# A change to a kernel

A Trainium2 kernel in Tile. Each change is traced through the code before it is run; then its result is given, and at the end why.

## The inputs

From the reference program:

~~~python
D_MODEL = 1024
BATCH = 1
SEQ = 2048
DEPTH = 1
CTX_LEN = 256
GRID_W = 64
D_FOURIER = 512
N_FOURIER_GROUPS = 4
FOURIER_GROUP = D_FOURIER // N_FOURIER_GROUPS
D_RET = 512
N_RET_HEADS = 4
RET_HEAD_DIM = D_RET // N_RET_HEADS
D_MIX = D_FOURIER + D_RET
IN_SPLITS = (D_FOURIER, 2 * D_FOURIER, 2 * D_FOURIER + D_RET,
             2 * D_FOURIER + 2 * D_RET, 2 * D_FOURIER + 3 * D_RET)
D_IN = 2 * D_FOURIER + 4 * D_RET
RET_CHUNK = 128
ROPE_BASE = 10000.0
QK_SCALE = RET_HEAD_DIM ** -0.5
EPS = 1e-6
kernel_name = "hymba_fnet_retnet_prefix_dit_block"
_drawn_inputs = setup_inputs
def setup_inputs(seed: int = 0) -> dict:
    key = jax.random.key(seed)
    ks = jax.random.split(key, 16)
    n = jax.random.normal
    base_gamma = 1.0 - 2.0 ** (-5.0 - np.arange(N_RET_HEADS, dtype=np.float32))
    base_logit = jnp.asarray(np.log(base_gamma / (1.0 - base_gamma)), jnp.float32)
    return {
        "x": n(ks[0], (BATCH, SEQ, D_MODEL), jnp.float32),
        "c": n(ks[1], (BATCH, D_MODEL), jnp.float32),
        "ctx": n(ks[2], (BATCH, CTX_LEN, D_MODEL), jnp.float32),
        "c_ctx": n(ks[3], (D_MODEL,), jnp.float32),
        "w_ada": n(ks[4], (DEPTH, D_MODEL, 3 * D_MODEL), jnp.float32) * (0.5 * D_MODEL ** -0.5),
        "b_ada": n(ks[5], (DEPTH, 3 * D_MODEL), jnp.float32) * 0.01,
        "g_pre": 1.0 + 0.02 * n(ks[6], (DEPTH, D_MODEL), jnp.float32),
        "g_post": 1.0 + 0.02 * n(ks[7], (DEPTH, D_MODEL), jnp.float32),
        "w_in": n(ks[8], (DEPTH, D_MODEL, D_IN), jnp.float32) * D_MODEL ** -0.5,
        "w_fourier": n(ks[9], (DEPTH, N_FOURIER_GROUPS, FOURIER_GROUP, FOURIER_GROUP), jnp.float32) * FOURIER_GROUP ** -0.5,
        "decay_logit": base_logit[None, None, :] + 0.05 * n(ks[10], (DEPTH, 2, N_RET_HEADS), jnp.float32),
        "ret_gn_gain": 1.0 + 0.02 * n(ks[11], (DEPTH, D_RET), jnp.float32),
        "w_out": n(ks[12], (DEPTH, D_MIX, D_MODEL), jnp.float32) * D_MIX ** -0.5,
    }
def setup_inputs(seed=0):
    import zlib
    import numpy as np
    out = dict(_drawn_inputs(seed))
    spreads = {}
    factors = {'b_ada': 4.183, 'g_pre': 5.489, 'g_post': 8.0, 'ret_gn_gain': 8.0}
    for name, (base, spread) in spreads.items():
        noise = np.random.default_rng([zlib.crc32(name.encode()), seed]).standard_normal(out[name].shape)
        drawn = base * np.exp(spread * noise) if base else spread * noise
        out[name] = __import__('jax').numpy.asarray(drawn.astype(out[name].dtype))
    for name, factor in factors.items():
        out[name] = (out[name] * factor).astype(out[name].dtype)
    return out
~~~

## The kernel

This version passes the check below. Parts that the changes do not touch are left out, as marked.

~~~python
import math
from contextlib import ExitStack
import numpy as np
import concourse.bass as bass
import concourse.tile as tile
from concourse import mybir
from concourse._compat import with_exitstack
F32 = mybir.dt.float32
F32R = mybir.dt.float32r
AF = mybir.ActivationFunctionType
ALU = mybir.AluOpType
P = 128
DM = 1024
SEQ = 2048
CTX = 256
KT = DM // P
NH = 4
# ... lines 18 to 23 stand in the diff
@with_exitstack
def hymba_kernel(ctx: ExitStack, tc: tile.TileContext, a: dict, out: bass.AP):
    nc = tc.nc
    cst = ctx.enter_context(tc.tile_pool(name="cst", bufs=1))
    units = ctx.enter_context(tc.tile_pool(name="units", bufs=20))
    w4 = ctx.enter_context(tc.tile_pool(name="w4", bufs=4))
    w2 = ctx.enter_context(tc.tile_pool(name="w2", bufs=16))
    w1 = ctx.enter_context(tc.tile_pool(name="w1", bufs=2))
    st2 = ctx.enter_context(tc.tile_pool(name="st2", bufs=3))
    sml = ctx.enter_context(tc.tile_pool(name="sml", bufs=3))
    psp = ctx.enter_context(tc.tile_pool(name="psp", bufs=8, space=bass.MemoryType.PSUM))
    drm = ctx.enter_context(tc.tile_pool(name="drm", bufs=1, space=bass.MemoryType.DRAM))
    def unit(shape, dt, name):
        return units.tile(shape, dt, tag="unit", name=name)
    def wk(shape, name, dt=F32):
        return w2.tile(shape, dt, tag="w2", name=name)
    def ps(name, shape=(P, 512)):
        return psp.tile(list(shape), F32, tag="ps", name=name)
# ... lines 42 to 64 left out
    def x_load_t(t):
        xt = unit([P, KT, 256], F32, f"xtx{t}")
        nc.sync.dma_start(out=xt, in_=a["xT"][t])
        x_tiles[t] = xt
    def x_load_k(t):
        xks = []
        for b in range(2):
            xks.append(w4.tile([P, DM], F32, tag="w4", name="xk"))
# ... lines 73 to 83 left out
    def x_norm_rows(xt, rstd):
        pr = prs[0] = ps("pr", (P, 256))
        for b in range(2):
            nc.tensor.transpose(pr[:, b * P:(b + 1) * P],
                                rstd[:, b:b + 1].to_broadcast([P, P]), ident)
    def x_norm_mul(xt, rstd):
        pr = prs.pop(0)
        nc.vector.tensor_tensor(out=xt, in0=xt, in1=pr.unsqueeze(1).to_broadcast([P, KT, 256]),
                                op=ALU.mult)
    def mod(xt, kt, which, on_act=False):
# ... lines 94 to 99 left out
    def h_split(xt, nm, part=None, hl=None):
        if hl is None:
            hl = (unit([P, KT, 256], F32R, "hhi" + nm), unit([P, KT, 256], F32R, "hlo" + nm))
        ks = slice(None) if part is None else part
# ... lines 104 to 106 left out
    def w_units(nm):
        return [unit([P, 2, 2, 512], F32R, f"{nm}{u}") for u in range(4)]
    def w_split(wu, kt, raw, gain=None, eng=nc.vector, part=(0, 1)):
        hi, lo = wu[kt // 2][:, 0, kt % 2, :], wu[kt // 2][:, 1, kt % 2, :]
        if 0 in part:
            if gain is None:
                nc.scalar.copy(hi, raw)
            else:
                nc.scalar.activation(hi, raw, AF.Copy, scale=gain)
        if 1 not in part:
            return
        if gain is None:
            eng.tensor_tensor(out=lo, in0=raw, in1=hi.bitcast(F32), op=ALU.subtract)
        else:
            nc.vector.scalar_tensor_tensor(out=lo, in0=raw, scalar=gain, in1=hi.bitcast(F32),
                                           op0=ALU.mult, op1=ALU.subtract)
    def load_w(nm, src, col, gains=None):
        wu = w_units(nm)
        raws = {}
        def load(u):
            raws[u] = w4.tile([P, 2, 512], F32, tag="w4", name="wraw")
            nc.sync.dma_start(out=raws[u], in_=src[u * 256:(u + 1) * 256, col:col + 512]
                              .rearrange("(k p) n -> p k n", p=P))
        def split(u):
            raw = raws.pop(u)
            for j in range(2):
                kt = 2 * u + j
                w_split(wu, kt, raw[:, j, :], None if gains is None else gains[kt])
# ... lines 135 to 140 left out
    def proj_kt(o, hi, lo, tok, wu, kt, first, last):
        whi, wlo = wu[kt // 2][:, 0, kt % 2, :], wu[kt // 2][:, 1, kt % 2, :]
        mm(o, hi[:, kt, tok], whi, start=first, stop=False)
        mm(o, hi[:, kt, tok], wlo, start=False, stop=False)
        mm(o, lo[:, kt, tok], whi, start=False, stop=last)
    def proj(o, hi, lo, tok, wu):
        for kt in range(KT):
            proj_kt(o, hi, lo, tok, wu, kt, kt == 0, kt == KT - 1)
# ... lines 149 to 171 left out
    def kv_products(kf, kb, v):
        pf, pb = ps("pkvf"), ps("pkvb")
# ... lines 174 to 177 left out
    def scan(dst, prev, add, off):
        for h in range(NH):
            part = add(h) if callable(add) else add[:, h * P:(h + 1) * P]
            nc.vector.scalar_tensor_tensor(
                out=dst[:, h, :], in0=prev[:, h, :], scalar=CD[:, off + h:off + h + 1],
                in1=part, op0=ALU.mult, op1=ALU.add)
    def kv_operands(kr, v):
# ... lines 185 to 188 left out
        for j in range(2):
            hs = slice(2 * j, 2 * j + 2)
            hi, lo = (wk([P, 2, 2, P], n, F32R) for n in ("vhi", "vlo"))
# ... lines 192 to 197 left out
            lo_of(lo, t, hi)
            vs.append((hi, lo))
        return ks, vs
    def kv_both(ks, vs):
        pkv = [ps("pkv") for _ in range(2)]
        for h in range(NH):
            dst = pkv[h // 2][:, h % 2 * 256:h % 2 * 256 + 256]
            hi, lo = (t[:, h % 2] for t in vs[h // 2])
            mm(dst, ks[0][:, h, :], hi, start=True, stop=False)
            mm(dst, ks[0][:, h, :], lo, start=False, stop=False)
# ... lines 208 to 213 left out
    gp_ = nc.gpsimd
# ... lines 215 to 221 left out
    xt0 = [unit([P, KT, 256], F32, f"xt0{i}") for i in range(2)]
# ... lines 223 to 225 left out
    def x0_sq(i, q, on_dve=False):
        if q == 0:
            sq0[i] = unit([P, KT, 256], F32, "sq")
# ... lines 229 to 236 left out
    def x0_sum(i, n=1):
        p1 = ps("pss", (P, 2))
# ... lines 239 to 247 left out
    def x0_rows(rstd):
        pr = ps("pr", (P, 256))
        for b in range(2):
            nc.tensor.transpose(pr[:, b * P:(b + 1) * P],
                                rstd[:, b:b + 1].to_broadcast([P, P]), ident)
        rb.append(pr)
# ... lines 254 to 259 left out
    def load_ada(kt):
        ada[kt] = unit([P, 2, KT, P], F32, "ada")
        nc.sync.dma_start(out=ada[kt], in_=a["ada_ss"][kt])
    def load_raw(kt, behind=None):
        raws[kt] = w4.tile([P, 2, 512], F32, tag="w4", name="wraw")
        if behind is not None:
            nc.gpsimd.tensor_copy(raws[kt][:, 0, 0:1], behind)
        nc.sync.dma_start(out=raws[kt], in_=a["w_in"][kt * P:(kt + 1) * P, 1536:2560]
# ... lines 268 to 273 left out
    def ada_rows(kt):
        pg = ps("pga", (P, 2 * P))
# ... lines 276 to 282 left out
    def ada_cols(kt):
        pm = ps("pm", (P, 2, 2))
        rows, m = arows.pop(kt), m_all[kt]
# ... lines 286 to 291 left out
    def w_hi(kt, js=(0, 1)):
# ... lines 293 to 295 left out
    def w_lo(kt, eng, js=(0, 1)):
        raw = raws[kt]
        for j in js:
            wu = (wk_u, wv_u)[j]
            hi, lo = wu[kt // 2][:, 0, kt % 2, :], wu[kt // 2][:, 1, kt % 2, :]
            eng.tensor_tensor(out=lo, in0=raw[:, j, :], in1=hi.bitcast(F32), op=ALU.subtract)
# ... lines 302 to 311 left out
    def mod_lo(i, kt):
        z, sh = xt0[i][:, kt, :], m_all[kt][:, 1 - i, 0:1]
        hi, lo = hl0[i][0][:, kt, :].bitcast(F32), hl0[i][1][:, kt, :]
        nc.vector.scalar_tensor_tensor(out=lo, in0=z, scalar=sh, in1=hi, op0=ALU.add,
                                       op1=ALU.subtract)
    def first_mm(i, kt, js=(0, 1)):
        hi, lo = hl0[i]
        for wu, acc in [((wk_u, pk), (wv_u, pv))[j] for j in js]:
            for b in range(2):
                proj_kt(acc[2 * i + b], hi, lo, slice(b * P, (b + 1) * P), wu, kt,
# ... lines 322 to 333 left out
    def log_decay():
# ... lines 335 to 339 left out
        gp_.tensor_tensor(out=z, in0=z, in1=e, op=ALU.mult)
        gp_.tensor_tensor(out=z2, in0=z, in1=z, op=ALU.mult)
        gp_.memset(hp, 1.0 / 15.0)
        for d in (13, 11, 9, 7, 5, 3, 1):
            gp_.tensor_tensor(out=hp, in0=hp, in1=z2, op=ALU.mult)
            gp_.tensor_scalar(out=hp, in0=hp, scalar1=1.0 / d, scalar2=None, op0=ALU.add)
    def log_decay_2():
        gp_.tensor_tensor(out=hp, in0=hp, in1=z, op=ALU.mult)
        gp_.tensor_scalar(out=hp, in0=hp, scalar1=-2.0, scalar2=None, op0=ALU.mult)
        gp_.tensor_scalar(out=lg, in0=dl, scalar1=0.0, scalar2=None, op0=ALU.min)
        gp_.tensor_tensor(out=lg, in0=lg, in1=hp, op=ALU.add)
        gp_.tensor_scalar(out=CD, in0=lg, scalar1=float(P), scalar2=None, op0=ALU.mult)
        for d, i, g, b in ((KF, 0, 0, 0.0), (KB, 1, 1, 0.0), (QF, 2, 0, LNQ), (QB, 3, 1, LNQ)):
            gp_.tensor_scalar(out=d, in0=lg[:, g * NH:(g + 1) * NH], scalar1=cidx[:, i:i + 1],
                              scalar2=b, op0=ALU.mult, op1=ALU.add)
    def silu_c():
        nc.vector.memset(csil32, 0.0)
        nc.scalar.activation(csil, c_col.rearrange("p (v k) -> p v k", v=2), AF.Exp, scale=-1.0)
        nc.vector.tensor_scalar(out=csil, in0=csil, scalar1=1.0, scalar2=None, op0=ALU.add)
        nc.vector.reciprocal(csil, csil)
        tt(csil, csil, c_col.rearrange("p (v k) -> p v k", v=2), ALU.mult)
        nc.vector.tensor_copy(csil32[:, :, 0:2], csil.rearrange("p v k -> p k v"))
    wk_u, wv_u = w_units("wk"), w_units("wv")
    hl0 = [[unit([P, KT, 256], F32R, f"h{n}{i}") for n in ("hi", "lo")] for i in range(2)]
    def keep_warm(n):
        pd = ps("pd", (P, P))
        for _ in range(n):
# ... lines 367 to 373 stand in the diff
    def h_store(t, xt):
        nc.sync.dma_start(out=d_h[t], in_=xt)
    def x_prep(t):
        xt, rstd = x_tiles.pop(t)
        x_norm_rows(xt, rstd)
        x_norm_mul(xt, rstd)
        for kt in range(KT):
            mod(xt, kt, 0)
        h_store(t, xt)
        hls[t] = h_split(xt, f"x{t}")
        if t in d_hl:
            for i in range(2):
                nc.sync.dma_start(out=d_hl[t][:, i], in_=hls[t][i].bitcast(F32))
    def x_tile(t):
        x_load_t(t)
        x_stats(t, x_load_k(t))
    state = {"Sf": None, "Sb": None}
# ... lines 391 to 407 left out
    def kv_tail1(c, kr, v, kf, kb):
        pt = ps("pkT")
# ... lines 410 to 425 left out
    bg = []
    FB = [(0, 8), (4, 12), (2, 10), (6, 14), (1, 9), (5, 13), (3, 11), (7, 15)]
    hraw, hcs = {}, {}
    def h_raw(t):
        hraw[t] = []
        for c in FB[t]:
            n = slice(c % 2 * P, c % 2 * P + P)
            for r in range(2):
                hr = wk([P, 4, P], f"hr{t}")
                nc.sync.dma_start(out=hr, in_=d_h[c // 2][:, 4 * r:4 * r + 4, n])
                hraw[t].append(hr)
# ... lines 437 to 439 left out
    def h_comb(t):
        a11, a12, a21, a22 = hraw.pop(t)
        A = hcs[t] = {}
        s1, s2 = wk([P, 4, P], "hs1"), wk([P, 4, P], "hs2")
        for n in ("A11", "A12", "S2"):
            A[n] = w4.tile([P, 2, 4, P], F32R, tag="w4", name=n)
        for n in ("S1", "S3"):
            u = unit([P, 2, 2, 4, P], F32R, n)
            A[n], A["A22" if n == "S1" else "S4"] = u[:, 0], u[:, 1]
        hl_split(A["A11"], a11)
        hl_split(A["A12"], a12)
        tt(s1, a21, a22, ALU.add)
        tt(s2, s1, a11, ALU.subtract)
        hl_split(A["S2"], s2)
        hl_split(A["S1"], s1)
        hl_split(A["A22"], a22)
        tt(a21, a11, a21, ALU.subtract)
        hl_split(A["S3"], a21)
        tt(a12, a12, s2, ALU.subtract)
        hl_split(A["S4"], a12)
    Bw = {}
    def b_load(r, g, i):
        raw = w4.tile([P, 2, 512], F32, tag="w4", name="braw")
        row = (4 * r + 2 * i) * P
        nc.sync.dma_start(out=raw, in_=a["w_in"][row:row + 256, 512 * g:512 * g + 512]
                          .rearrange("(k p) n -> p k n", p=P))
        return raw
    def b_split(n, i, raw):
        if i == 0:
            Bw[n] = [unit([P, 2, 2, 512], F32R, f"{n}{j}") for j in range(2)]
        hl_split(Bw[n][i], raw)
    def less(x, n, i):
        for j in range(2):
            tt(x, x, Bw[n][i][:, j].bitcast(F32), ALU.subtract)
    def b_plain(n, r, g):
        for i in range(2):
            b_split(n, i, b_load(r, g, i))
    def b_T1():
        for i in range(2):
# ... lines 479 to 490 stand in the diff
            x = b_load(1, 0, i)
            less(x, "T2", i)
            b_split("T4", i, x)
    def kr_of(p1, c):
        return rotary(p1, cs_load(c))
    d_dec = drm.tile([P, 3, NH, P], F32, name="d_dec")
    def decay_tables():
        idx = wk([P, 4, P], "idx")
        nc.sync.dma_start(out=idx, in_=a["idx"])
        tabs_ = [wk([P, NH, P], n) for n in ("D", "QFt", "QBt", "E")]
        for h in range(NH):
            lf, lb = lg[:, h:h + 1], lg[:, NH + h:NH + h + 1]
            for t, i, d, b in zip(tabs_, (0, 2, 3, 1), (lf, lf, lb, lb), (lnq, lnq, lnq, 0.0)):
                nc.scalar.activation(t[:, h, :], idx[:, i, :], AF.Exp, scale=d, bias=b)
        nc.gpsimd.tensor_tensor(out=tabs_[0], in0=tabs_[0], in1=tabs_[3], op=ALU.mult)
        for i in range(3):
            nc.sync.dma_start(out=d_dec[:, i], in_=tabs_[i])
# ... lines 508 to 512 left out
    def rg_of(p3, c):
        rg = wk([P, 512], "rg")
        nc.scalar.activation(rg, p3, AF.Silu)
        nc.sync.dma_start(out=d_rg[c], in_=rg)
    ckv, xk2 = [], []
    pend = []
    def first_tile():
        hi, lo = hl0[1]
        accs(2, pv)
        for b in range(2):
            proj(pv[2 + b], hi, lo, slice(b * P, (b + 1) * P), wv_u)
        for j in range(KT):
            w_split(wr_u, j, wr_raw[j], eng=gp_ if j in (1, 3) else nc.vector,
                    part=(0, 1) if j > 1 else (1,))
            if j in (0, 1, 3, 4):
# ... lines 528 to 532 left out
                else:
                    ckv.append(kv)
# ... lines 535 to 540 left out
        xk2.append(x_load_k(2))
        p3 = ps("pr")
        def gate(b, kts):
            for kt in kts:
                proj_kt(p3, hi, lo, slice(b * P, (b + 1) * P), wr_u, kt, kt == 0, kt == KT - 1)
# ... lines 546 to 550 left out
        xt = x_tiles.pop(1)[0]
        for kt in range(KT):
# ... lines 553 to 557 left out
        rg_of(p3, 0)
        pend[:] = [(0, *krv[0], *ops)]
        p3 = ps("pr")
        gate(1, range(KT))
        kv_tail1(*pend[0])
        kv_tail2(*pend[0])
        rg_of(p3, 1)
        pend[:] = [(1, *krv[1], *kv_operands(*krv[1]))]
    rb, pk, pv = [], [], []
    C, X = slice(1, 2), slice(0, 1)
    def accs(n, acc):
        acc += [ps(f"p0{len(acc)}") for _ in range(n)]
# ... lines 570 to 577 left out
    with tc.manual_schedule(engines={ENG.PE, ENG.DVE, ENG.Activation, ENG.Pool, ENG.SP}):
        pd = ps("pd", (P, P))
        for _ in range(6):
# ... lines 581 to 621 left out
        for kt in range(1, KT + 1):
# ... lines 623 to 644 left out
            if kt == KT - 3:
                x_load_t(1)
                wr_raw = []
                for j in range(KT):
                    wr_raw.append(wk([P, 512], "wrr"))
                    nc.sync.dma_start(out=wr_raw[j], in_=a["w_in"][j * P:(j + 1) * P, 2560:3072])
                xk1 = x_load_k(1)
                wr_u = w_units("wr")
            if kt == KT - 1:
                log_decay_2()
                for j in range(2):
                    w_split(wr_u, j, wr_raw[j], part=(0,))
        for m in m_all:
            shift.append(m[:, :, 0])
            scal.append(m[:, :, 1])
        h_store(0, xt0[1])
        first_tile()
        x_stats(2, xk2.pop())
    def gate_acc(kt):
        wa = w4.tile([P, DM], F32, tag="w4", name="wag")
# ... lines 665 to 671 left out
    def gate_fin():
        ones = wk([P, P], "ones")
        nc.vector.memset(ones, 1.0)
        for j in range(2):
            js = slice(j * 512, (j + 1) * 512)
            bg_, gp = wk([P, 512], "bg"), wk([P, 512], "gpost")
            nc.sync.dma_start(out=bg_, in_=a["b_gate"][:, js].to_broadcast([P, 512]))
            nc.sync.dma_start(out=gp, in_=a["g_post"][:, js].to_broadcast([P, 512]))
            pg = ps("pg")
            mm(pg, ones, GG[:, js], start=True, stop=True)
            tt(bg_, pg, bg_, ALU.add)
            tt(GG[:, js], bg_, gp, ALU.mult)
    def k_part(c, hi, lo, tok):
        p1 = ps("pk")
        proj(p1, hi, lo, tok, wk_u)
        return kr_of(p1, c)
    def v_part(c, hi, lo, tok):
        p2 = ps("pv")
        proj(p2, hi, lo, tok, wv_u)
        return v_of(p2, c)
    def rg_part(c, hi, lo, tok):
# ... lines 693 to 698 stand in the diff
            c = 2 * t + b
            tok = slice(b * P, (b + 1) * P)
            kr = k_part(c, hi, lo, tok)
            kv_tail1(*pend[0])
            v = v_part(c, hi, lo, tok)
            kv_tail2(*pend[0])
            pend[:] = [(c, kr, v, *kv_operands(kr, v))]
            if b == 0:
                x_prep(t + 1)
            if b == 1 and t + 2 < NT:
                x_tile(t + 2)
            if t == 3 and b == 0:
# ... lines 711 to 743 stand in the diff
        return R[j // 4][:, j % 4, :]
    def product(o, A, B, first):
        for kt in range(4):
            whi, wlo = B[kt // 2][:, 0, kt % 2, :], B[kt // 2][:, 1, kt % 2, :]
            for i, (x, w) in enumerate(((0, whi), (0, wlo), (1, whi))):
                mm(o, A[:, x, kt, :], w, start=(first and kt + i == 0),
                   stop=(kt + i == 5), skip_group_check=not first)
    def two(dst, x, y, sign):
        nc.vector.scalar_tensor_tensor(out=dst, in0=x, scalar=2.0, in1=y, op0=ALU.mult,
                                       op1=ALU.add if sign > 0 else ALU.subtract)
    def stt(dst, x, sc, y):
        nc.vector.scalar_tensor_tensor(out=dst, in0=x, scalar=sc, in1=y, op0=ALU.mult,
                                       op1=ALU.add)
    def copy_of(src, n):
        d = wk([P, 512], n)
        nc.scalar.copy(d, src)
        return d
    fgs = {}
    def fg_T(t, b):
        x, c = fgs.pop((t, b)), FB[t][b]
        pt = ps("pfT")
# ... lines 765 to 775 left out
    def f_tile(t):
        A, j = hcs.pop(t), FB[t][0]
        X = ps("pX")
        product(X, A["A11"], Bw["B11"], True)
        p1 = copy_of(X, "p1")
        if t:
            fg_T(t - 1, 1)
        else:
            kv_tail1(*pend[0])
        Y = ps("pY")
        product(Y, A["A12"], Bw["B21"], True)
        tt(blk(j), Y, p1, ALU.add)
        if t:
            fg_T(t - 1, 0)
        else:
            kv_tail2(*pend[0])
        product(X, A["S2"], Bw["T2"], False)
# ... lines 793 to 799 stand in the diff
            product(X, A["S3"], Bw["T3"], False)
            tt(p4, p4, X, ALU.add)
            f_second(j, p4)
            butterfly(t)
            last.update(X=X, Z=Z, A=A, u2=u2)
            return
        h_comb(t + 1)
        product(Z, A["S1"], Bw["T1"], True)
# ... lines 808 to 813 stand in the diff
        f_second(j, X)
        butterfly(t)
        if t + 2 < NT:
            h_raw(t + 2)
    def butterfly(t):
        i = t // 4
        if t % 4 == 1 or t % 4 == 3:
            j = i if t % 4 == 1 else i + 2
            tt(blk(j + 4), blk(j), blk(j + 4), ALU.subtract)
            two(blk(j), blk(j), blk(j + 4), -1)
        if t % 4 == 3:
            tt(blk(i + 2), blk(i), blk(i + 2), ALU.subtract)
            two(blk(i), blk(i), blk(i + 2), -1)
            tt(blk(10 + i), blk(10 + i), blk(14 + i), ALU.subtract)
            two(blk(14 + i), blk(14 + i), blk(10 + i), 1)
            for k in (8, 12):
                stt(blk(k + 2 + i), blk(k + 2 + i), -RH, blk(k + i))
                two(blk(k + i), blk(k + i), blk(k + 2 + i), -1)
    def put(u, i, src):
        nc.scalar.copy(u[:, 0, i, :], src)
        eng = nc.gpsimd if i else nc.vector
        eng.tensor_tensor(out=u[:, 1, i, :], in0=src, in1=u[:, 0, i, :].bitcast(F32),
                          op=ALU.subtract)
    def load_table(k):
        tb = unit([P, 2, 4, 256], F32R, f"tab{k}")
# ... lines 839 to 843 left out
    def ops_pair(r):
        p0, q0, p1, q1, an = PAIRS[r]
        c_, s_ = math.cos(an), math.sin(an)
        us = ops[r] = [unit([P, 2, 2, 512], F32R, f"op{r}{i}") for i in range(2)]
# ... lines 848 to 850 left out
        yield
        nc.scalar.activation(tb, blk(p1), AF.Copy, scale=s_)
        stt(tb, blk(q1), c_, tb)
        yield
        for i, op in enumerate((ALU.add, ALU.subtract)):
            for j, (x0, d) in enumerate(((p0, ta), (q0, tb))):
# ... lines 857 to 859 left out
                yield
    def ops_even():
        ops[0] = []
        for j in (2, 0):
            u = unit([P, 2, 2, 512], F32R, f"ope{j}")
            for i in range(2):
                put(u, i, blk(j + i))
            ops[0].append(u)
            yield
# ... lines 869 to 874 left out
    def fold_wf(ccs, wfa):
        weo.append(unit([P, 2, 2, 4, P], F32R, "weo"))
        for i, dst in enumerate((weo[0][:, 0], weo[0][:, 1])):
            pw = ps("pw")
            mm(pw, ccs[:, i, :], wfa, start=True, stop=True)
            p3 = pw.rearrange("p (g n) -> p g n", g=4)
            nc.scalar.copy(dst[:, 0], p3)
            lo_of(dst[:, 1], p3, dst[:, 0])
    def cls_T(r, g):
        tb, ops_ = tabs[r], ops[r]
        gs = slice(g * P, (g + 1) * P)
        pt = ps("pT")
# ... lines 887 to 902 left out
    def cls_y(r, T, g):
        th, tl = T
        pp, pq = ps("pp", (P, 258)), ps("pq", (P, 256))
        n = 256 if r else 258
        for dst, wm, cs in ((pp[:, :n], weo[0][:, 0], slice(0, n)),
                           (pq, weo[0][:, 1], slice(256, 512))):
# ... lines 909 to 916 left out
        if r:
# ... lines 918 to 920 left out
            s4 = sg[g].rearrange("p (m r e) -> p r m e", r=2, e=8)
            gate(s4[:, :, :, r], y4[:, 0])
            gate(s4[:, ::-1, ::-1, 8 - r], y4[:, 1])
        else:
            for i, op in enumerate((ALU.subtract, ALU.add)):
                tt(y12[:, i, 0:128], p_sb[:, 0:128], pq[:, 128:256], op)
                tt(y12[:, i, 128:255], p_sb[:, 129:256], pq[:, 1:128], op)
            s16 = sg[g].rearrange("p (m e) -> p m e", e=16)
            s8 = sg[g].rearrange("p (m e) -> p m e", e=8)
            gate(s16[:, :, 4], y12[:, 0, 0:128])
            gate(s16[:, ::-1, 12], y12[:, 1, 0:128])
            gate(s8[:, 0:129:128, 0], p_sb[:, 128:257:128])
            gate(s8[:, 1:128, 0], y12[:, 0, 128:255])
            gate(s8[:, 129:256, 0][:, ::-1], y12[:, 1, 128:255])
    gains = [None] * 4 + [gn_col[:, i:i + 1] for i in range(4)]
    chunks = {}
    class Chunk:
        pass
    hx, hq, qts = {}, {}, {}
# ... lines 940 to 946 stand in the diff
        hx[p, i] = w4.tile([P, 4, 256], F32, tag="w4", name=f"hx{p}")
        nc.sync.dma_start(out=hx[p, i], in_=d_h[p][:, 4 * i:4 * i + 4, :])
    def split_h(p, i):
        if (p, i) not in hx:
            return
        x = hx.pop((p, i))
        h = hq[p, i] = unit([P, 2, 4, 256], F32R, f"hq{p}")
        nc.scalar.copy(h[:, 0], x)
        lo_of(h[:, 1], x, h[:, 0])
    def load_sd(c):
        ch = chunk(c)
        ch.sd = unit([P, 4, NH, P], F32, f"sd{c}")
        nc.sync.dma_start(out=ch.sd.rearrange("p s h d -> p s (h d)"), in_=d_st[c])
        ch.rg = wk([P, 512], "rgl")
        nc.sync.dma_start(out=ch.rg, in_=d_rg[c])
    def half(o, hl, wu, part):
        for kt in range(4 * part, 4 * part + 4):
            proj_kt(o, hl[:, 0], hl[:, 1], slice(0, P), wu, kt, kt == 0, kt == KT - 1)
    def q_steps(p, rots=None):
        qts[p] = []
        cs = wk([P, 2, 256], "qcs")
        nc.sync.dma_start(out=cs, in_=a["rotq"][p])
        pq = []
        def q(s):
            if s % 2 == 0:
                pq.append(ps("pq"))
            o = pq[s // 2][:, s % 2 * 256:s % 2 * 256 + 256]
            for kt in range(KT):
                h = hq[p, kt // 4]
                whi = wq_u[kt // 2][:, 0, kt % 2, s * P:(s + 1) * P]
                wlo = wq_u[kt // 2][:, 1, kt % 2, s * P:(s + 1) * P]
                mm(o, whi, h[:, 0, kt % 4], start=(kt == 0), stop=False)
                mm(o, wlo, h[:, 0, kt % 4], start=False, stop=False)
                mm(o, whi, h[:, 1, kt % 4], start=False, stop=(kt == KT - 1))
            if s % 2:
                if rots is None:
                    rot_q(s // 2)
                else:
                    rots.append(lambda: rot_q(s // 2))
        def rot_q(j):
            src = pq[j].rearrange("p (a n) -> p a n", a=2)
            m1, m2, qt = (wk([P, 2, 256], n) for n in ("qa", "qb", "qt"))
            tt(m1, src, cs[:, 0, :].unsqueeze(1).to_broadcast([P, 2, 256]), ALU.mult)
            tt(m2, src, cs[:, 1, :].unsqueeze(1).to_broadcast([P, 2, 256]), ALU.mult)
            A, B = slice(0, 64), slice(64, P)
            for e, r in ((0, A), (1, B)):
                for dst, x, y, op in ((A, m1[r, 0], m2[r, 1], ALU.subtract),
                                      (B, m2[r, 0], m1[r, 1], ALU.add)):
                    eng = nc.gpsimd if dst == r else nc.vector
                    eng.tensor_tensor(out=qt[dst, e, :], in0=x, in1=y, op=op)
            qts[p].append(qt)
        return [lambda s=s: q(s) for s in range(4)]
    dec = []
    def retention(c):
        ch = chunks[c]
        sd, qt = ch.sd, qts[c // 2]
        tok = slice(c % 2 * P, c % 2 * P + P)
        DT = dec[0]
        wide = c < WIDE
        if wide:
            qh, ql = wk([P, NH, P], "qh", F32R), wk([P, NH, P], "ql", F32R)
            S2 = unit([P, 2, 2, NH, P], F32R, f"S2{c}")
            nc.scalar.copy(S2[:, 0, 0], sd[:, 2])
            for j in range(2):
                nc.scalar.copy(qh[:, 2 * j:2 * j + 2], qt[j][:, :, tok])
        yield
        Sb = state["Sb"]
        psc = ps("psc")
        for h in range(NH):
            mm(psc[:, h * P:(h + 1) * P], sd[:, 0, h, :], qt[h // 2][:, h % 2, tok],
               start=True, stop=True)
        if wide:
            for j in range(2):
                hs = slice(2 * j, 2 * j + 2)
                lo_of(ql[:, hs], qt[j][:, :, tok], qh[:, hs])
# ... lines 1022 to 1024 left out
        else:
            qd = [wk([P, NH, P], n) for n in ("qfT", "qbT")]
            for i, dst in enumerate(qd):
                for j in range(2):
                    hs = slice(2 * j, 2 * j + 2)
                    tt(dst[:, hs], qt[j][:, :, tok], dec[1][:, i, hs], ALU.mult)
        mk = wk([P, NH, P], "mk")
        tt(mk, psc.rearrange("p (h n) -> p h n", h=NH), DT, ALU.mult)
        yield
        po = ps("po")
# ... lines 1035 to 1037 left out
        if wide:
            pc = [ps(f"pc{j}") for j in range(2)]
# ... lines 1040 to 1068 left out
        yield
# ... lines 1070 to 1076 left out
        yield
        y = ch.y = unit([P, 2, KT, P], F32R, f"y{c}")
        pt = ps("pyT")
        for h in range(NH):
            nc.tensor.transpose(pt[:, h * P:(h + 1) * P], on[:, h, :], ident)
        p3 = pt.rearrange("p (h n) -> p h n", h=NH)
        nc.scalar.copy(y[:, 0, 4:8, :], p3)
        lo_of(y[:, 1, 4:8, :], p3, y[:, 0, 4:8, :])
# ... lines 1085 to 1092 left out
    def out_steps(c):
        ch = chunks[c]
        def o(j, part):
            if j == 0 and part == 0:
                ch.po = [ps(f"pout{i}") for i in range(2)]
                ch.ss = sml.tile([P, 2], F32, tag="oss", name="oss")
                ch.t = [wk([P, 512], f"t{i}") for i in range(2)]
            half(ch.po[j], ch.y, wo_u[j], part)
            if part == 1:
# ... lines 1102 to 1104 left out
    def out_fin(c):
        ch = chunks.pop(c)
# ... lines 1107 to 1111 left out
        if c == 0:
            xo = w4.tile([P, DM], F32, tag="w4", name="xo")
# ... lines 1114 to 1116 left out
            for j in range(2):
                js = slice(j * 512, (j + 1) * 512)
# ... lines 1119 to 1122 left out
        for j in range(2):
            js = slice(j * 512, (j + 1) * 512)
# ... lines 1125 to 1132 left out
    d_yf = drm.tile([NCH, P, 4, P], F32, name="d_yf")
    def spill(g):
        nc.sync.dma_start(out=d_yf[:, :, g, :].rearrange("c p n -> p c n"),
                          in_=sg[g].rearrange("p (c n) -> p c n", c=NCH))
    def w_load(src, col, n=4, first=0):
        raws_ = []
        for u in range(first, first + n):
            raws_.append(w4.tile([P, 2, 512], F32, tag="w4", name="wraw"))
            nc.sync.dma_start(out=raws_[-1], in_=src[u * 256:(u + 1) * 256, col:col + 512]
                              .rearrange("(k p) n -> p k n", p=P))
        return raws_
    LAG, QA = 2, 2
    N1 = NCH - 1
    rets = {}
    bg = []
    def pull(n):
        while n > 0 and bg:
            if next(bg[0], 0) == 0:
                bg.pop(0)
            else:
                n -= 1
    def gen(f):
        def w():
            f()
            yield 1
        return w()
    def gen1(g):
        for _ in g:
# ... lines 1161 to 1184 stand in the diff
        p5 = copy_of(Z, "p5")
        product(Z, A["S4"], Bw["B22"], False)
        fg_sum(NT - 1, 1, X, p5)
# ... lines 1188 to 1206 stand in the diff
            return cls_T(order_f[k], g)
        def Y(k, g, t):
            cls_y(order_f[k], t, g)
        pend = []
        for k in range(2):
            for g in range(4):
# ... lines 1213 to 1230 stand in the diff
        nc.sync.dma_start(out=dec[0], in_=d_dec[:, 0])
        nc.sync.dma_start(out=dec[1], in_=d_dec[:, 1:3])
        load_h(6, 0)
# ... lines 1234 to 1250 stand in the diff
        raw_o = w_load(a["w_out"], 0)
        def wo_split(j, kts, eng=nc.vector, part=(0, 1)):
            for kt in kts:
                w_split(wo_u[j], kt, raw_o[kt // 2][:, kt % 2, :], gains[kt], eng, part)
        def y15_split(g):
            y15 = chunks[N1].y
            src = sg[g][:, N1 * P:]
            nc.scalar.copy(y15[:, 0, g, :], src)
# ... lines 1259 to 1282 stand in the diff
                load_h(5, 0)
                load_h(5, 1)
                q2[2]()
        Y(*pend.pop(0))
        wo_split(0, (4, 5))
        for _ in rets.pop(N1):
            pass
        for g in range(3):
            y15_split(g)
        q2[3]()
        y15_split(3)
        wo_split(0, (6, 7))
        split_h(5, 0)
        split_h(5, 1)
        next(rets[N1 - 1])
        wo_u.append(w_units("wo1"))
        raw_o = w_load(a["w_out"], 512)
# ... lines 1300 to 1302 left out
    def chunk_step(i):
        c = N1 - i
        co, pq = c + LAG, c // 2 - 1
        if c % 2 and pq >= 0:
            if i > LAG:
                load_h(pq, 1)
            qn[pq] = q_steps(pq)
        if c % 2 == 0 and pq >= 1:
            load_h(pq - 1, 0)
# ... lines 1312 to 1324 left out
        if co == 0:
            plan.append("F0")
        for f in plan:
# ... lines 1328 to 1333 left out
            elif f[:3] == "wo1":
                wo_split(1, *{"a": ((0, 1), gp_), "b": ((2, 3), gp_), "c": (range(4, KT),)}[f[3]])
            elif f == "h1":
                split_h(pq, 1)
            elif f == "h0":
                if pq >= 1:
                    split_h(pq - 1, 0)
            elif f == "C":
                for _ in rets.pop(c + 1, ()):
                    pass
            elif f == "B-":
                next(rets[c + 1])
            elif c >= 0:
                if f == "P":
                    rets[c] = retention(c)
                next(rets[c])
# ... lines 1350 to 1353 left out
    with tc.manual_schedule(engines={ENG.PE}):
        for i in range(MAN, NCH + LAG):
            chunk_step(i)
def _tables():
# ... lines 1358 to 1371 left out
    tok = np.arange(SEQ)
    ar = (tok // 64)[:, None] * inv[None, :]
    ac = (tok % 64)[:, None] * inv[None, :]
    an = np.concatenate([ar, ac], 1)
    cos, sin = np.cos(an), np.sin(an)
    d["rot"] = np.stack([cos, -sin, sin], 1).reshape(NCH, P, 3, 64)
    d["rotq"] = np.stack([np.tile(f.T, (2, 1)) for f in (cos, sin)], 1).reshape(
        P, 2, NT, 256).transpose(2, 0, 1, 3)
    def ang(nn, ll):
        return 2 * np.pi * ((nn[:, None] * ll[None, :]) % SEQ) / SEQ
    n128, m128 = np.arange(P), 16 * np.arange(128)
    tabs = []
    for r in (2, 1, 5):
# ... lines 1385 to 1388 left out
        tabs.append(np.concatenate(cols, 1))
# ... lines 1390 to 1393 left out
    tabs.append(np.concatenate(cols, 1))
    t = np.stack(tabs).astype(np.float32).reshape(4, P, 1, 4, 256)
    hi = (((t.view(np.uint32) + 0x800) >> 12) << 12).view(np.float32)
    d["tabs"] = np.concatenate([hi, t - hi], 2)
    return {k: np.ascontiguousarray(v.astype(np.float32)) for k, v in d.items()}
def _layouts(i):
# ... lines 1400 to 1403 left out
    d["xT"] = x.reshape(NT, 256, KT, P).transpose(0, 3, 2, 1)
# ... lines 1405 to 1417 left out
    w = i["w_in"][0].copy()
    w[:, 1536:2048] = i["w_in"][0][:, 1536 + head.reshape(-1)]
    w[:, 1024:1536] = i["w_in"][0][:, 1024 + head.reshape(2, 2, 2, 64).transpose(0, 2, 1, 3)
                                   .reshape(-1)]
    d["w_in"] = w
# ... lines 1423 to 1426 left out
def _build(arrays):
# ... lines 1428 to 1431 left out
    out = nc.dram_tensor("out_0", (SEQ, DM), F32, kind="ExternalOutput").ap()
# ... lines 1433 to 1435 left out
def kernel(**inputs):
# ... lines 1437 to 1440 left out
    return r.results[0]["out_0"].reshape(1, SEQ, DM)
~~~

## The check

Each version is built for the chip and then run in the instruction-level simulator with its race detector on. The run must end, and the outputs must be finite and agree with the reference within bounds. A version can fail by a data race, a semaphore race, a deadlock, NaN or inf, wrong values, a read of memory that it has not written, or a refusal by the build. The simulator fills memory that was never written with NaN and refuses most reads of bytes that still belong to an earlier tile. Tile gives a tile its slot at its first write; tiles of one tag take their slots in the order in which the code first writes them, while other ready work may be reordered; a deadlock over slots is found when the kernel is built. The race detector takes semaphore waits and drains, with what follows from them, as order. Queue order serves between TensorE's matmuls and transposes, except in the row-tile case below; on another engine it does not order a compute instruction's write after an earlier compute instruction's read, whatever the distance. It also counts as data races, when nothing orders them, two engines on one PSUM bank and 32-partition quadrant, reads included; two matmuls from different row tiles of one tiling mode into one bank and quadrant; and two Pool instructions in which different Q7 cores both read or both write the same 16 partitions, the cores being counted from each operand's start partition. A wait on an engine's compute instruction covers its earlier compute instructions. Most reads of SBUF or PSUM bytes last written under another tensor's name are refused, padding included.

## Change 1, to the kernel above

~~~diff
--- before.py
+++ after.py
@@ -18,6 +18,7 @@
 NCH = SEQ // P
 NT = SEQ // 256
 WIDE = 12
+RG = 4
 EPS = 1e-6
 QK_SCALE = float(P) ** -0.5
 RH = 1.0 / math.sqrt(2.0)
@@ -367,7 +368,8 @@
             nc.tensor.transpose(pd, ident, ident)
     ENG = mybir.EngineType
     d_h = [drm.tile([P, KT, 256], F32, name=f"d_h{t}") for t in range(NT)]
-    d_hl = {t: drm.tile([P, 2, KT, 256], F32, name=f"d_hl{t}") for t in (7,)}
+    d_hl = {t: drm.tile([P, 2, KT, 256], F32, name=f"d_hl{t}") for t in range(RG, NT)}
+    d_wr = drm.tile([4, P, 2, 2, 512], F32, name="d_wr")
     d_st = [drm.tile([P, 4, 512], F32, name=f"d_st{c}") for c in range(NCH)]
     d_rg = [drm.tile([P, 512], F32, name=f"d_rg{c}") for c in range(NCH)]
     hls = {}
@@ -479,12 +481,15 @@
             x, y = b_load(0, 1, i), b_load(0, 0, i)
             tt(x, x, y, ALU.subtract)
             b_split("T1", i, x)
-    def b_T23():
+    def b_T2():
+        for i in range(2):
+            x = b_load(1, 1, i)
+            less(x, "T1", i)
+            b_split("T2", i, x)
+    def b_T3():
         for i in range(2):
             x, y = b_load(1, 1, i), b_load(0, 1, i)
             tt(y, x, y, ALU.subtract)
-            less(x, "T1", i)
-            b_split("T2", i, x)
             b_split("T3", i, y)
     def b_T4():
         for i in range(2):
@@ -693,6 +698,8 @@
         p3 = ps("pr")
         proj(p3, hi, lo, tok, wr_u)
         rg_of(p3, c)
+    jobs = {(4, 1): lambda: b_plain("B11", 0, 0), (5, 0): lambda: b_plain("B21", 1, 0),
+            (5, 1): b_T1, (6, 1): b_T2}
     for t in range(1, NT - 1):
         hi, lo = hls.pop(t)
         for b in range(2):
@@ -711,33 +718,31 @@
                 decay_tables()
             if 1 <= t <= 4:
                 gate_acc(2 * (t - 1) + b)
-            if t == 5 and b == 0:
-                gate_fin()
-            if t == NT - 2 and b == 1:
-                b_plain("B11", 0, 0)
-                b_plain("B21", 1, 0)
-            rg_part(c, hi, lo, tok)
+            if t == 1 and b == 1:
+                for u in range(4):
+                    nc.sync.dma_start(out=d_wr[u], in_=wr_u[u].bitcast(F32))
+            if (t, b) in jobs:
+                jobs[t, b]()
+            if t < RG:
+                rg_part(c, hi, lo, tok)
     hi, lo = hls.pop(NT - 1)
     toks = [slice(b * P, (b + 1) * P) for b in range(2)]
-    b_T1()
+    b_T3()
     krs = [k_part(NCH - 2, hi, lo, toks[0])]
     kv_tail1(*pend[0])
     krs.append(k_part(NCH - 1, hi, lo, toks[1]))
     kv_tail2(*pend[0])
-    b_T23()
+    b_plain("B22", 1, 1)
+    h_raw(0)
     v = v_part(NCH - 2, hi, lo, toks[0])
     pend[:] = [(NCH - 2, krs[0], v, *kv_operands(krs[0], v))]
+    h_comb(0)
     v = v_part(NCH - 1, hi, lo, toks[1])
-    h_raw(0)
+    b_T4()
+    h_raw(1)
     kv_tail1(*pend[0])
-    rg_part(NCH - 2, hi, lo, toks[0])
     kv_tail2(*pend[0])
     pend[:] = [(NCH - 1, krs[1], v, *kv_operands(krs[1], v))]
-    b_plain("B22", 1, 1)
-    h_comb(0)
-    h_raw(1)
-    b_T4()
-    rg_part(NCH - 1, hi, lo, toks[1])
     R = [unit([P, 4, 512], F32, f"R{i}") for i in range(4)]
     d_sg = drm.tile([4, P, SEQ], F32, name="d_sg")
     def blk(j):
@@ -793,7 +798,7 @@
         u2 = copy_of(X, "u2")
         Z = ps("pZ")
         if t == NT - 1:
-            wq_prep()
+            rg_prep()
             W = ps("pW")
             product(W, A["A22"], Bw["T4"], True)
             p4 = copy_of(W, "p4")
@@ -808,6 +813,8 @@
         p5 = copy_of(Z, "p5")
         product(X, A["S3"], Bw["T3"], False)
         fg_sum(t, 1, X, p5)
+        if t == 4:
+            gate_fin()
         product(Z, A["S4"], Bw["B22"], False)
         fg_sum(t, 0, Z, u2)
         product(X, A["A22"], Bw["T4"], False)
@@ -940,7 +947,7 @@
     def chunk(c):
         return chunks.setdefault(c, Chunk())
     def load_h(p, i):
-        if p in d_hl:
+        if p == NT - 1:
             hq[p, i] = unit([P, 2, 4, 256], F32R, f"hq{p}")
             nc.gpsimd.dma_start(out=hq[p, i], in_=d_hl[p][:, :, 4 * i:4 * i + 4, :])
             return
@@ -1161,24 +1168,39 @@
             yield 1
     def load_tab(k):
         tabs[order_f[k]] = load_table(k)
-    wq_u, raw_q, wfs, last = [], [], [], {}
-    def wq_load():
-        for kt in range(KT):
-            raw_q.append(wk([P, 512], "wqr"))
-            nc.sync.dma_start(out=raw_q[kt], in_=a["w_in"][kt * P:(kt + 1) * P, 1024:1536])
-    def wq_prep():
-        wq_u.extend(w_units("wq"))
-        for kt in range(KT):
-            w_split(wq_u, kt, raw_q[kt], eng=gp_ if kt % 2 else nc.vector)
-        load_h(7, 0)
-        load_h(7, 1)
+    wfs, last, rgh = [], {}, {}
+    def rg_load(c):
+        rgh[c] = [w4.tile([P, KT, P], F32R, tag="w4", name="rgh") for _ in range(2)]
+        for i in range(2):
+            nc.sync.dma_start(out=rgh[c][i].bitcast(F32),
+                              in_=d_hl[c // 2][:, i, :, c % 2 * P:c % 2 * P + P])
+    def rg_prep():
+        wr_u[:] = w_units("wr2")
+        for u in range(4):
+            nc.sync.dma_start(out=wr_u[u].bitcast(F32), in_=d_wr[u])
+        rg_load(NCH - 1)
         load_tab(0)
         wfs.extend(load_wf())
+        rg_load(NCH - 2)
+    def rg_rest():
+        for c in range(NCH - 1, 2 * RG - 1, -1):
+            p3 = ps("pr")
+            hi, lo = rgh.pop(c)
+            for kt in range(KT):
+                proj_kt(p3, hi, lo, slice(0, P), wr_u, kt, kt == 0, kt == KT - 1)
+                if kt == KT - 1:
+                    rg_of(p3, c)
+                    if c - 2 >= 2 * RG:
+                        rg_load(c - 2)
+                if kt % 2:
+                    yield 1
+    rg_gen = rg_rest()
+    def fill(n):
+        for _ in range(n):
+            next(rg_gen, 0)
     with tc.manual_schedule(engines={ENG.PE}):
         for t in range(NT):
             f_tile(t)
-            if t == NT - 2:
-                wq_load()
     with tc.manual_schedule(engines={ENG.PE, ENG.DVE, ENG.Activation, ENG.Pool, ENG.SP}):
         X, Z, A = last["X"], last["Z"], last["A"]
         product(Z, A["S1"], Bw["T1"], True)
@@ -1188,19 +1210,15 @@
         fg_sum(NT - 1, 0, Z, last["u2"])
         bg.append(gen1(ops_pair(2)))
         pull(9)
-        rots = []
-        q7 = q_steps(7, rots)
-        q7[0]()
-        q7[1]()
+        sg = [unit([P, SEQ], F32, f"sg{g}") for g in range(4)]
+        fill(4)
         fg_T(NT - 1, 1)
         fg_T(NT - 1, 0)
-        sg = [unit([P, SEQ], F32, f"sg{g}") for g in range(4)]
         for g in range(4):
             nc.sync.dma_start(out=sg[g], in_=d_sg[g])
-        q7[2]()
+        fill(2)
         fold_wf(*wfs)
-        q7[3]()
-        rots[0]()
+        fill(2)
         load_tab(1)
         bg.append(gen1(ops_pair(1)))
         def T(k, g):
@@ -1213,18 +1231,19 @@
                 pend.append((k, g, T(k, g)))
                 if len(pend) > 2:
                     Y(*pend.pop(0))
+                fill(3)
                 pull(2 - k)
-                if (k, g) == (0, 0):
-                    rots[1]()
                 if (k, g) == (0, 3):
                     bg.append(gen1(ops_pair(5)))
                     load_tab(2)
         load_tab(3)
-        while bg or pend:
-            pull(1)
-            if pend:
-                Y(*pend.pop(0))
-        bg.append(gen1(ops_even()))
+        raw_q = w_load(a["w_in"], 1024)
+        wq_u = w_units("wq")
+        for kt in range(KT):
+            bg.append(gen(lambda kt=kt: w_split(wq_u, kt, raw_q[kt // 2][:, kt % 2, :],
+                                                eng=gp_ if kt % 2 and kt < 7 else nc.vector)))
+        load_h(7, 0)
+        load_h(7, 1)
         load_sd(N1)
         dec.append(wk([P, NH, P], "DT"))
         dec.append(unit([P, 2, NH, P], F32, "dec"))
@@ -1234,17 +1253,19 @@
         load_h(6, 1)
         for g in range(4):
             pend.append((2, g, T(2, g)))
-            if g == 1:
-                rets[N1] = retention(N1)
-                next(rets[N1])
-            if g == 2:
-                next(rets[N1])
-            if len(pend) > 2:
+            Y(*pend.pop(0))
+            pull(3)
+        bg.append(gen1(ops_even()))
+        for f in q_steps(7):
+            if pend:
                 Y(*pend.pop(0))
+            f()
             pull(1)
-            if g == 3:
-                split_h(6, 0)
-                split_h(6, 1)
+        pull(9)
+        rets[N1] = retention(N1)
+        next(rets[N1])
+        split_h(6, 0)
+        split_h(6, 1)
         load_sd(N1 - 1)
         wo_u = [w_units("wo0")]
         q2 = q_steps(6)
@@ -1259,24 +1280,23 @@
             lo_of(y15[:, 1, g, :], src, y15[:, 0, g, :])
         for g in range(4):
             pend.append((3, g, T(3, g)))
-            if g < 3:
+            if g:
                 Y(*pend.pop(0))
             if g == 0:
                 next(rets[N1])
                 wo_split(0, (0, 1))
             if g == 1:
                 q2[0]()
+                next(rets[N1])
                 wo_split(0, (2, 3), part=(0,))
+            if g == 2:
+                wo_split(0, (2, 3), part=(1,))
                 next(rets[N1])
-                wo_split(0, (2, 3), part=(1,))
-            if g == 2:
                 q2[1]()
-                Y(*pend.pop(0))
             if g == 3:
                 rets[N1 - 1] = retention(N1 - 1)
                 next(rets[N1 - 1])
                 next(rets[N1 - 1])
-                Y(*pend.pop(0))
                 spill(0)
                 spill(1)
                 load_sd(N1 - 2)
~~~

### Trace

1. The hunks, in order.
- `RG = 4` is added.
- `d_hl` grows from tile 7 to tiles 4..7, and DRAM `d_wr` [4,P,2,2,512] is added.
- `b_T23` is split into `b_T2` and `b_T3`.
- `jobs` places the B11, B21, T1 and T2 builds in the tile loop. `wr_u` is stored to `d_wr` at t=1, b=1. `rg_part` runs only for t<4.
- The tail after the loop is reordered: T3, B22, `h_comb(0)`, T4.
- `f_tile(7)` calls `rg_prep`, and `gate_fin` moves to t=4.
- `load_h` takes the `d_hl` path only for p=7.
- `wq_load`/`wq_prep` give way to `rg_load`, `rg_prep`, `rg_rest` and `fill` (tags w4, unit, ps, w2).
- In the manual section, `fill` replaces the q7 steps. The drain `while bg or pend` is removed. The wq splits go into `bg`, and `raw_q` takes four w4 slots.
- The T(2,g) loop, `q_steps(7)`, the retention steps and the T(3,g) loop are reordered.

2. Unit slots in the tile loop (20). From t=4, wr is dead, so wk+wv hold 8.
- At (5,1): 8, hls5 2, hls6 2, B11+B21 4, x7 1 and T1 2 make 19.
- At (6,0), with hls6, x7 and hls7: 8+6+5 = 19.
- At (6,1), x7 is gone: 8+6+4+T2 2 = 20. It fits.
- T3 comes after hls6 has died: wk, wv 8, hls7 2, five pairs 10, so 20.
- B22 comes after both `k_part` calls have released wk: 16+2 = 18, and `h_comb(0)` brings 20.
- T4 follows the last `v_part`, so wv and hls7 (6) are free: 14+2 = 16, and the four R make 20.

This reaches the f phase with seven B pairs, S and R, and no larger set. The space question closes here.

3. Does `b_T3` still see the right weights? It builds `y = b_load(0,1) - b_load(1,1)` from raw loads, with x unmodified at the subtraction, as before. `b_T2` subtracts T1 from a fresh (1,1) load, and T1 is built at (5,1), before (6,1). `b_T4` reads T2, which also exists. Closed.

4. Who writes `d_hl` and `d_wr` before they are read? `x_prep(t)` stores both halves for every t in `d_hl`, and tiles 4..7 are prepared at t=3..6. `d_wr[u]` is stored at t=1, after `wr_u` was split in `first_tile`. `rg_prep` reads them in `f_tile(7)`. For c=15..8, `c // 2` runs 7..4, all keys of `d_hl`. The slice `c % 2 * P : +P` is 128 of 256 tokens, [P,8,128] = 4096 B per partition, which equals the w4 slot of `[P, DM]` F32. The SP copies have F32 on both sides through `bitcast`, so they ask for no cast, which the Trainium skill reserves for GpSimd DMA. `load_h` for p=6 still takes the ordinary `d_h` path. Closed.

5. Does `rg_rest` finish before wr2 and the rgh tiles are needed elsewhere? It covers 8 chunks with yields at kt=1,3,5,7, so 32 steps. The fills are 4+2+2 and then 3 in each of eight passes, 32 in all. Chunk 8 calls `rg_of` at kt=7 before its last yield, so every gate is stored. `rg_load(c - 2)` gives 13,12,...,8. Each accumulator has `start` at kt=0 and `stop` at kt=7, in its own ps tile. This closes.

6. w4 near the new `raw_q`: four raw tiles fill the four slots, then `load_h(6,0)` and `load_h(6,1)` wait for the first two. Could T(2,0) need w4 and so block the splits behind it? In the passing code `raw_o` also held four w4 slots when T(3,0) was issued, ahead of `wo_split(0, (0, 1))` on manually ordered engines, so `cls_T` cannot need a w4 slot there. The hx DMAs wait only on `raw_q` splits pulled inside the T(2,g) loop, and nothing ahead of those splits reads hx. No cycle is visible.

7. Now the generator that builds the operands of T. `T(k, g)` calls `cls_T(order_f[k], g)`, which takes `tb, ops_ = tabs[r], ops[r]`. `ops_pair` has a yield after ta, a yield after tb, then one in each of the 2x2 inner trips: 6 steps. In steps 3 to 6, i=0 comes first with j=0,1, then i=1 with j=0,1. `pull(n)` counts one per step, and exhausted generators cost nothing.
- ops_pair(2): `pull(9)` finishes its 6 steps and pops it.
- ops_pair(1): during k=0, `pull(2 - k)` is 2. At g=0,1,2 that gives 6 steps, and at g=3 the generator is popped. It is complete before T(1,0).
- The third pair: `bg.append(gen1(ops_pair(5)))` comes after the pull of (0,3). During k=1, `pull(1)` runs at g=0,1,2,3: 4 steps. Steps 5 and 6 remain.

8. Is there a pull between that loop and T(2,0)? The old code had `while bg or pend: pull(1) ...`, which ran steps 5 and 6 and emptied `bg`. The diff deletes it. In its place stand `load_tab(3)`, `w_load`, `w_units`, eight appends to `bg`, `load_h`, `load_sd`, the dec tiles with their DMAs, and `load_h(6,·)`. The printed bodies of these helpers do not pull; the rest of `load_table` is left out, but its head only makes a unit. The next line is `pend.append((2, g, T(2, g)))` with g=0, and only afterwards `Y(*pend.pop(0))` and `pull(3)`.

9. Could T(2,0) do without the missing parts? `order_f[2]` is 5 by the order of the appends (2, 1, 5) and the table list `for r in (2, 1, 5)`. The operands of the class are the four blocks p0±ta and q0±tb in `us`, two [P,2,2,512] units. Step 4 ends after the `ALU.add` half, so both `ALU.subtract` blocks are unwritten. The products are in lines left out, but a class whose table has four 256-wide blocks contracts over all four. Whichever index picks the unit, either the second unit has had no write or one half of each unit has not.

10. Can scheduling rescue it? The section is under `manual_schedule` for all five engines, and dependencies follow program order. The writes in the first `pull(3)` of g=0 therefore come after the reads of T(2,0), as writes after reads. T(2,0) reads bytes that are unwritten under the name op5·. If the slot is reused, they belong to an earlier unit tile, which is refused; if not, they are NaN fill. If a whole unit has no write at all, the read may be stopped while building, but the fault is the same one.

11. Remaining places. `pend` still holds two Y of k=1 when k=2 begins; the order of pops is kept and four stay for the q7 loop and later. wq: `pull(3)` at g=0 does steps 5, 6 and kt 0, g=1 and g=2 do kt 1..6, g=3 does kt 7, so `wq_u` is complete before `q_steps(7)` emits matmuls. `ops_even` has its steps pulled over four `pull(1)` and `pull(9)`, ahead of T(3,0). Only the third pair is short.

12. Weighing: the slots, the rg spill and the fill count close. The missing two steps of `ops_pair(5)` before T(2,0) are certain on every schedule and met before any wrong number could be compared. The forecast is a read of operand bytes not yet written. Less likely, the builder reports the same read as a refusal or a block.

Verdict before the run: it reads memory that it has not written, or goes out of bounds (chance of passing: 7 in 100).

### Result

The version read memory that it had not written, or went out of bounds.

~~~text
RuntimeError: Attempt to read data for sbuf tensor op51_4810 (id: 672) accessed memory that's potentially conflicting with
  - op11_4575 (line 38, id: 640)
~~~

## Trying a fix

Trace steps 7 to 10 found it: `op51` is the second unit of `ops_pair(5)`, read by T(2,0) before its writes; `op11` is the earlier unit whose bytes it still meets. The repair must run the two owed steps before T(2,0), while `bg` holds only that generator.

~~~diff
--- before.py
+++ after.py
@@ -1237,4 +1237,5 @@
                     bg.append(gen1(ops_pair(5)))
                     load_tab(2)
+        pull(9)
         load_tab(3)
         raw_q = w_load(a["w_in"], 1024)
~~~

`pull(9)` runs steps 5 and 6 and empties `bg`, so both op5 units are written before T(2,0). The wq splits then finish by g=2, still ahead of `q_steps(7)`. The blocks that pair 5 reads are released earlier, which eases the unit tag. The remaining risk is a fault hidden behind the first one, in the reordered retention steps, or a new one in slot waits of the manual section, which the build would find; the pull itself adds no tile. Chance of passing: 80 in 100.

The patched version passed the check.

The run confirms that emitting the owed steps before T(2,0) closes the fault; it does not single out the placement, and the patched version was not run on a chip. The patch cures the fault and keeps the whole change. "While `bg` holds only that generator" is no requirement: `pull` takes `bg[0]` first, so `pull(2)` just before `for g in range(4):` of class 2 would likewise emit both steps (not run).

## Why change 1 failed

The deciding rule comes from the check: most reads of SBUF or PSUM bytes last written under another tensor's name are refused, this one among them. Making the tile earlier does not help; its writes have to stand before the reader in program order. Before the change, the deleted `while bg or pend:` loop supplied that.

A chip would be harmed too, though not run: by the code the TensorE reads of T(2,0) precede the writes and would take stale operand bytes.

The trace in hindsight. The cause was the right one. Steps 7 and 8 decided it: four of six steps pulled, the drain loop gone, and T(2,0) ahead of the next pull.

Step 11 is false in "four stay for the q7 loop and later". k=1 ends with two entries in `pend`, each pass of k=2 appends one and pops one, so two stay, and the q7 loop pops both.

Step 3 has the operands of T3 the wrong way round. `tt(y, x, y, ALU.subtract)` makes `b_load(1, 1)` minus `b_load(0, 1)`, before the change as after it, so the step's conclusion that T3 is unchanged stands.

Step 9 rested on left-out lines for which unit or half is missing and on a guess that the class contracts over all four blocks. The message confirms that `op51` was read too early and leaves the layout open. It also settles step 10's alternative of reused slot against NaN fill: the slot was reused. The trace named no second fault, and the pass of the patched version showed none.

To carry over. When a change removes a loop that drains a queue of generator steps, count the steps pulled before the first consumer of what they write against the generator's yields. Here six were needed and four were pulled.
